# A change to a kernel

A Trainium2 kernel in Tile for eight cores. Each change is traced through the code before it is run; then its result is given, and at the end why.

## The inputs

From the reference program:

~~~python
D_MODEL = 1024
BATCH = 1
SEQ = 1024
DEPTH = 2
N_MIXERS = 2
N_LAYERS_A = (DEPTH + N_MIXERS - 1) // N_MIXERS
N_LAYERS_B = DEPTH // N_MIXERS
LRU_WIDTH = D_MODEL
LRU_HEADS = 4
LRU_HEAD_DIM = LRU_WIDTH // LRU_HEADS
CONV_WIDTH = 4
LRU_C = 8.0
MIN_RAD = 0.9
MAX_RAD = 0.999
POOL_WINDOWS = (2, 4, 8, 16)
POOL_GROUPS = len(POOL_WINDOWS)
POOL_GROUP_DIM = D_MODEL // POOL_GROUPS
D_FF = 4 * D_MODEL
N_MOD = 6
EPS = 1e-6
kernel_name = "hybrid_rglru_multiscale_pool_adaln"
_drawn_inputs = setup_float32
def setup_float32(seed: int = 0) -> dict:
    key = jax.random.key(0)
    ks = jax.random.split(key, 26)
    f32 = jnp.float32
    nrm = lambda k, shape, s: (jax.random.normal(k, shape, f32) * s)
    d, w, hd, na, nb = D_MODEL, LRU_WIDTH, LRU_HEAD_DIM, N_LAYERS_A, N_LAYERS_B
    rad = jnp.sqrt(jax.random.uniform(ks[15], (na, w), f32, MIN_RAD ** 2, MAX_RAD ** 2))
    return {
        "x": nrm(ks[0], (BATCH, SEQ, d), 1.0),
        "c": nrm(ks[1], (BATCH, d), 1.0),
        "w_mod": nrm(ks[2], (DEPTH, d, N_MOD * d), 0.5 * d ** -0.5),
        "b_mod": nrm(ks[3], (DEPTH, N_MOD * d), 0.02),
        "norm_mix_g": 1.0 + nrm(ks[4], (DEPTH, d), 0.05),
        "norm_ffn_g": 1.0 + nrm(ks[5], (DEPTH, d), 0.05),
        "lru_w_y": nrm(ks[6], (na, d, w), d ** -0.5),
        "lru_b_y": nrm(ks[7], (na, w), 0.02),
        "lru_w_in": nrm(ks[8], (na, d, w), d ** -0.5),
        "lru_b_in": nrm(ks[9], (na, w), 0.02),
        "lru_conv_w": nrm(ks[10], (na, CONV_WIDTH, w), CONV_WIDTH ** -0.5),
        "lru_conv_b": nrm(ks[11], (na, w), 0.02),
        "lru_w_a": nrm(ks[12], (na, LRU_HEADS, hd, hd), hd ** -0.5),
        "lru_b_a": nrm(ks[13], (na, LRU_HEADS, hd), 0.02),
        "lru_w_x": nrm(ks[14], (na, LRU_HEADS, hd, hd), hd ** -0.5),
        "lru_b_x": nrm(ks[16], (na, LRU_HEADS, hd), 0.02),
        "lru_lambda": jnp.log(rad) - jnp.log1p(-rad),
        "lru_w_out": nrm(ks[17], (na, w, d), w ** -0.5),
        "lru_b_out": nrm(ks[18], (na, d), 0.02),
        "pool_w": nrm(ks[19], (nb, POOL_GROUPS, POOL_GROUP_DIM, POOL_GROUP_DIM), POOL_GROUP_DIM ** -0.5),
        "pool_scale": 1.0 + nrm(ks[20], (nb, d), 0.1),
        "ffn_w1": nrm(ks[21], (DEPTH, d, D_FF), d ** -0.5),
        "ffn_w2": nrm(ks[22], (DEPTH, D_FF, d), D_FF ** -0.5),
        "final_norm_g": 1.0 + nrm(ks[23], (d,), 0.05),
    }
def setup_float32(seed=0):
    import zlib
    import numpy as np
    out = dict(_drawn_inputs(seed))
    spreads = {}
    factors = {'norm_mix_g': 3.223,
     'lru_b_y': 8.0,
     'lru_b_in': 5.359,
     'lru_conv_b': 5.288,
     'lru_b_a': 8.0,
     'lru_b_x': 8.0,
     'lru_b_out': 8.0,
     'norm_ffn_g': 3.31,
     'pool_scale': 3.232}
    for name, (base, spread) in spreads.items():
        noise = np.random.default_rng([zlib.crc32(name.encode()), seed]).standard_normal(out[name].shape)
        drawn = base * np.exp(spread * noise) if base else spread * noise
        out[name] = __import__('jax').numpy.asarray(drawn.astype(out[name].dtype))
    for name, factor in factors.items():
        out[name] = (out[name] * factor).astype(out[name].dtype)
    return out
def setup_inputs():
    return {k: jnp.asarray(v).astype(jnp.bfloat16) for k, v in setup_float32(0).items()}
~~~

## The kernel

This version passes the check below. Parts that the changes do not touch are left out, as marked.

~~~python
import numpy as np
import ml_dtypes
from concourse import mybir
import concourse.bass as bass
from concourse.libnrt import get_dma_mask_from_physical, logical_to_physical_core_id, PhysicalAddress
F32 = mybir.dt.float32
BF = mybir.dt.bfloat16
ALU = mybir.AluOpType
ACT = mybir.ActivationFunctionType
EPS = 1e-6
WINS = (2, 4, 8, 16)
def input_shard_spec():
# ... lines 13 to 22 left out
def _tables():
# ... lines 24 to 31 left out
    for r in range(8):
# ... lines 33 to 39 left out
        for g, w in enumerate(WINS):
# ... lines 41 to 43 left out
            else:
                first[r, :, g, :16] = band[:, g, :16]
                tt = np.arange(16)[:, None] - 16
                first[r, :16, g, 16:] = ((tt > th - w)) / float(w)
    return cst, band.astype(ml_dtypes.bfloat16), first.astype(ml_dtypes.bfloat16)
def kernel(tc, ins, outs):
    nc = tc.nc
    out = outs[0]
    POOL = mybir.EngineType.Pool
# ... lines 53 to 57 left out
    pid = nc.sync.partition_id()
    gpid = nc.gpsimd.partition_id()
    from contextlib import ExitStack
    es = ExitStack()
    with es:
        cp = es.enter_context(tc.sbuf_pool(name="cp", bufs=1))
        wp = es.enter_context(tc.sbuf_pool(name="wp", bufs=3))
# ... lines 65 to 68 left out
        V, S, G, PE = nc.vector, nc.scalar, nc.gpsimd, nc.tensor
        def mm(name="mm"):
            return pp.tile([128, 512], F32, name=name, tag="mm")
        def sm(name="sm"):
            return ps.tile([128, 512], F32, name=name, tag="sm")
        def T(shape, dt, name, tag=None):
            return cp.tile(shape, dt, name=name, tag=tag or name)
        SYNC = mybir.DependencyInfo(mybir.DependencyClass.Sync, mybir.DependencyReason.DATA)
        issued = []
        pace = [4]
        def load(dst, src):
            i = nc.sync.dma_start(out=dst, in_=src)
            if len(issued) >= pace[0]:
                tc.add_manual_dep(i.ins, issued[-pace[0]], SYNC, reason="load pacing")
            issued.append(i.ins.name)
            return i
        def load_split(dst, src, n):
            k = dst.shape[1] // n
            for i in range(n):
                load(dst[:, i * k:(i + 1) * k], src[:, i * k:(i + 1) * k])
        rows1 = T([8, 256], F32, "rows1")
# ... lines 90 to 96 stand in the diff
                        pattern=[[-1, 128]], channel_multiplier=1)
        dum = T([128, 1], F32, "dum")
        V.memset(dum[:], 1.0)
        ones = T([128, 128], BF, "ones")
        V.memset(ones[:], 1.0)
        def table(func):
            S.activation(dum[:], dum[:], func)
        lamr = T([4, 128], BF, "lamr")
        S.dma_start(out=lamr[:], in_=ins["lru_lambda"].rearrange("l (t p) -> (l t) p", p=128))
        crow = T([8, 128], BF, "crow")
        nc.sync.dma_start(out=crow[:], in_=ins["c"][0, :].rearrange("(t p) -> t p", p=128))
        wm1 = T([128, 8, 256], BF, "wm1")
        wmv = ins["w_mod"].rearrange("l (k p) e -> l p k e", p=128)
        for i in range(2):
            load(wm1[:, 4 * i:4 * i + 4, :], wmv[0, :, 4 * i:4 * i + 4, bass.ds(pid * 256, 256)])
        gmr = T([16, 128], BF, "gmr")
        nc.sync.dma_start(out=gmr[:], in_=ins["norm_mix_g"].rearrange("l (t p) -> (l t) p", p=128))
        xtt = T([128, 2, 1024], BF, "xtt")
# ... lines 115 to 125 stand in the diff
        prmB = T([44, 128], BF, "prmB")
        def rows_load(tile, srcs):
            a = 0
            for n, src in srcs:
                G.dma_start(out=tile[a:a + n, :], in_=src)
                a += n
# ... lines 132 to 152 stand in the diff
            w1[l] = wp.tile([128, 8, 2048], BF, name=f"w1_{l}", tag="wff")
# ... lines 154 to 170 stand in the diff
        def warm(n):
            w_ = sm("warm")
# ... lines 173 to 179 stand in the diff
            rows_load(prmA, (
                (4, ins["lru_b_in"].rearrange("l (t p) -> (l t) p", p=128)),
                (16, ins["lru_conv_w"].rearrange("l k (t p) -> (l k t) p", p=128)),
                (4, ins["lru_conv_b"].rearrange("l (t p) -> (l t) p", p=128)),
            ))
            epst = T([128, 1], F32, "epst")
            V.memset(epst[:], EPS)
            table(ACT.Tanh)
            cth = T([8, 128], F32, "cth")
            S.activation(cth[:], crow[:], ACT.Tanh, scale=0.5)
            la = T([4, 128], F32, "la")
            cs = T([8, 128], F32, "cs")
# ... lines 192 to 204 left out
            m1ps = sm("m1ps")
# ... lines 206 to 210 left out
            V.tensor_scalar(lw[:], le[:], 1.0, 1.0, ALU.add, ALU.subtract)
            lz = T([4, 128], F32, "lz")
            V.tensor_scalar(lz[:], lw[:], 0.0, None, ALU.is_equal)
            V.tensor_tensor(lw[:], lw[:], lz[:], ALU.add)
            V.reciprocal(lw[:], lw[:])
            V.tensor_tensor(lw[:], lw[:], le[:], ALU.mult)
            V.tensor_tensor(ll[:], ll[:], lz[:], ALU.add)
            ss = [T([128, 1], F32, f"ss{i}") for i in range(3)]
            rs = [T([128, 1], F32, f"rs{i}") for i in range(3)]
# ... lines 220 to 226 stand in the diff
                (4, ins["lru_b_a"].rearrange("l h (t p) -> (l h t) p", p=128)),
                (4, ins["lru_b_x"].rearrange("l h (t p) -> (l h t) p", p=128)),
                (4, ins["lru_b_y"].rearrange("l (t p) -> (l t) p", p=128)),
                (16, ins["norm_ffn_g"].rearrange("l (t p) -> (l t) p", p=128)),
                (8, ins["lru_b_out"].rearrange("l (t p) -> (l t) p", p=128)),
                (8, ins["pool_scale"].rearrange("l (t p) -> (l t) p", p=128)),
            ))
            htx = mm("htx")
# ... lines 235 to 248 left out
            xTb = T([128, 8, 256], BF, "xTb")
# ... lines 250 to 294 left out
            hT = T([128, 8, 260], BF, "hT")
# ... lines 296 to 324 left out
            ygp = []
            def wy_mm(f):
                p_ = mm("yg")
# ... lines 328 to 332 left out
            PB = T([128, 44], F32, "PB")
# ... lines 334 to 341 left out
            def conv(f):
                p_ = sm("cv")
# ... lines 344 to 352 left out
            av = thr
            tl = T([128, 4, 256], F32, "tl")
            uu = thi
            snd = T([128, 8], F32, "snd")
            def gate(f):
                hh, jt = f // 2, f % 2
                p_ = mm("gate")
                for g, w in enumerate((wa, wx)):
                    for it in range(2):
                        PE.matmul(p_[:, g * 256:g * 256 + 256], lhsT=w[:, 2 * hh + it, jt * 128:(jt + 1) * 128],
# ... lines 363 to 368 stand in the diff
                hs_ = slice(2 * hh, 2 * hh + 2)
                S.activation(tl[:, hs_, :], thr[:, hs_, :], ACT.Tanh, scale=-0.5)
                S.activation(av[:, hs_, :], thr[:, hs_, :], ACT.Exp)
            def head_u(hh):
                hs_ = slice(2 * hh, 2 * hh + 2)
                V.scalar_tensor_tensor(out=uu[:, hs_, :], in0=av[:, hs_, :], scalar=1.0, in1=uu[:, hs_, :], op0=ALU.add, op1=ALU.mult)
            for f in range(3):
# ... lines 376 to 390 stand in the diff
                mp = sm("mp")
                for q in range(n):
                    for k in range(8):
                        PE.matmul(mp[:, q:q + 1], lhsT=wmm[:, k, (q0 + q) * 128:(q0 + q + 1) * 128], rhs=condT[:, k:k + 1], start=k == 0, stop=k == 7)
                return mp
            def mod_rows(q0, n, bias, rows, sem, mp):
# ... lines 397 to 402 stand in the diff
                PE.transpose(mt[0:n, 0:128], ms[:], idf[:])
                mr = T([n, 128], F32, f"mr{q0}")
                V.tensor_tensor(mr[:], mt[0:n, 0:128], bias[:], ALU.add)
                inc = cc.remote_dma_broadcast_einops(rows[:], mr[:], remote_sem=sem, repeat="R q p -> S (R q) p")
                cc.wait_inc(sem, inc, acquire=[rows[:]])
            for hh in range(2):
                S.activation(tl[:, 2 * hh:2 * hh + 2, :], tl[:, 2 * hh:2 * hh + 2, :], ACT.Sqrt)
            mod_rows(0, 4, bm2, rows2, sems[2], mod_mm(0, 4))
            warm(46)
            head_u(1)
            G.tensor_tensor(uu[:, 1, :], uu[:, 1, :], tl[:, 1, :], ALU.mult)
            G.tensor_tensor(uu[:, 3, :], uu[:, 3, :], tl[:, 3, :], ALU.mult)
            V.tensor_tensor(uu[:, 0, :], uu[:, 0, :], tl[:, 0, :], ALU.mult)
            G.tensor_tensor(uu[:, 2, :], uu[:, 2, :], tl[:, 2, :], ALU.mult)
            for f in (0, 1, 3, 2):
                V.tensor_tensor_scan(tl[:, f, :], av[:, f, :], uu[:, f, :], 0.0, ALU.mult, ALU.add)
            V.tensor_copy(snd[:, 4:8].unsqueeze(2), tl[:, :, 255:256])
# ... lines 420 to 431 stand in the diff
            zh = T([16, 1024], BF, "zh")
            ev = T([128, 8, 1024], BF, "ev", tag="ev")
            mp2 = sm("mp2")
            PE.transpose(mp2[:, 0:32], rows2[:], idf[0:32, 0:32])
            warm(20)
            mt2 = T([128, 32], F32, "mt2")
            V.tensor_copy(mt2[:], mp2[:, 0:32])
            gtm0, shf0, scf0, gtf0 = (mt2[:, 8 * i:8 * i + 8] for i in range(4))
            Af = [T([128, 8], F32, f"Af{l}") for l in range(2)]
            shb = [T([128, 8], BF, f"shb{l}") for l in range(2)]
            def ffn_mod(l, sc, sh):
                V.scalar_tensor_tensor(out=Af[l][:], in0=sc, scalar=1.0, in1=PB[:, 12 + 8 * l:20 + 8 * l], op0=ALU.add, op1=ALU.mult)
                V.tensor_copy(shb[l][:], sh)
# ... lines 445 to 456 stand in the diff
            def cb(a, b):
                return cst[:, a:b].unsqueeze(1).broadcast_to([128, 4, 8])
            V.tensor_tensor(Am[:], pbv[:, 0:4, :], cb(0, 8), ALU.mult)
            V.tensor_tensor(Am[:], Am[:], cb(8, 16), ALU.add)
            V.tensor_tensor(Em[:], pbv[:, 4:8, :], cb(16, 24), ALU.mult)
            hin = T([128, 4, 8], F32, "hin")
            V.tensor_tensor_scan(hin[:].rearrange("p q r -> p (q r)"), Am[:].rearrange("p q r -> p (q r)"),
# ... lines 464 to 472 stand in the diff
                pa = PhysicalAddress.from_phys(peer)
                mask = get_dma_mask_from_physical(int(arm), peer)
                parts = [(dst, src, mask)]
                if int(arm) == 127:
                    low = mask & -mask
                    while bin(low).count("1") < 8:
                        low |= (mask & ~low) & -(mask & ~low)
                    h_ = dst.shape[0] // 2
                    parts = [(dst[0:h_], src[0:h_], low), (dst[h_:2 * h_], src[h_:2 * h_], mask & ~low)]
                for d_, s_, m_ in parts:
                    cc.remote_dma(d_, s_, remote_sem=sem, pid=pa.pnc, routing_id=pa.rid, dma_engine_mask=m_)
            def pair_send(dst, src, sem):
                for arm in tc.SwitchCoreId([POOL], n=128):
                    sibling(arm, dst, src, sem)
# ... lines 487 to 493 stand in the diff
                    PE.matmul(wps[d // 2][:, (d % 2) * 256:(d % 2) * 256 + 256], lhsT=wout[:, f, d * 128:(d + 1) * 128],
                              rhs=yv[:, f, :], start=(f == 0 and d % 2 == 0), stop=f == 3, skip_group_check=True)
            x1 = T([128, 8, 256], F32, "x1")
# ... lines 497 to 510 stand in the diff
            warm(14)
# ... lines 512 to 526 stand in the diff
                grp = [mm("up") for _ in range(NG)]
                stp = sm("stp")
                def stat(k):
                    PE.matmul(stp[:, 0:256], lhsT=ones[:], rhs=sqb[:, k, :], start=k == 0, stop=k == 7)
                pend = []
                def second():
# ... lines 533 to 539 left out
                def evac(f, p_):
                    S.copy(cv[l][:, f:f + 1], p_[:, 256:257])
                    t_ = rot.tile([128, 256], BF, name="t_", tag="t_", bufs=3)
                    V.scalar_tensor_tensor(out=t_[:], in0=s_[:], scalar=cv[l][:, f:f + 1], in1=p_[:, 0:256], op0=ALU.mult, op1=ALU.add)
                    second()
                    pend.append((f, t_))
                for k in range(8):
                    for f in range(NG):
                        PE.matmul(grp[f][:, 0:257], lhsT=w1[l][:, k, f * 128:(f + 1) * 128], rhs=xA[:, k, 0:257], start=k == 0, stop=k == 7)
                    if k >= 3 and k < 7:
# ... lines 550 to 555 stand in the diff
                    evac(f, grp[f])
                for f in range(NG, 16):
                    p_ = mm("up2")
                    for k in range(8):
                        PE.matmul(p_[:, 0:257], lhsT=w1[l][:, k, f * 128:(f + 1) * 128], rhs=xA[:, k, 0:257], start=k == 0, stop=k == 7)
                    evac(f, p_)
# ... lines 562 to 564 left out
                return mse
        gbc = T([128, 1024], BF, "gbc", tag="xh")
        bandG = T([128, 4, 256], BF, "bandG", tag="xn1")
        bandA = T([128, 4, 256], BF, "bandA", tag="xn2")
        bfx = T([128, 4, 32], BF, "bfx")
        wpl = T([128, 8, 256], BF, "wpl")
        load(gbc[:], ins["final_norm_g"][:].partition_broadcast(128))
# ... lines 572 to 587 stand in the diff
            mt3 = T([128, 48], F32, "mt3")
            shm1, scm1, gtm1, shf1, scf1, gtf1 = (mt3[:, 8 * i:8 * i + 8] for i in range(6))
            A1 = T([128, 8], F32, "A1")
            gs1 = T([128, 8], F32, "gs1")
            wpA = wpl
            g_hi = T([48, 128], BF, "g_hi", tag="prmB")
            g_lo = T([48, 128], BF, "g_lo", tag="prmA")
            def layer1_mod(f):
                if f == 6:
                    mod_rows(4, 6, bm3, rows3, cc.sems[18], mp1)
                if f != 13:
                    return
                mp3 = sm("mp3")
                PE.transpose(mp3[:, 0:48], rows3[:], idf[0:48, 0:48])
                V.tensor_copy(mt3[:], mp3[:, 0:48])
                ffn_mod(1, scf1, shf1)
                V.tensor_copy(g_hi[:], rows3[:])
                V.tensor_tensor(g_lo[:], rows3[:], g_hi[:], ALU.subtract)
                V.scalar_tensor_tensor(out=A1[:], in0=scm1, scalar=1.0, in1=gm[:, 8:16], op0=ALU.add, op1=ALU.mult)
                V.tensor_tensor(gs1[:], gtm1, PB[:, 36:44], ALU.mult)
# ... lines 608 to 614 stand in the diff
            xb2 = T([128, 8, 256], BF, "xb2", tag="dg")
            x2 = x1
            def arrive(ds):
                for d in ds:
                    V.tensor_tensor(xb2[:, d, :], x1[:, d, :], qr_f[:, d, :], ALU.add)
                    S.activation(sqb[:, d, :], xb2[:, d, :], ACT.Square)
            def arrive2(ds):
                for d in ds:
                    V.tensor_tensor(x2[:, d, :], x1[:, d, :], qr_f[:, d, :], ALU.add)
            pieces = ((0, 1), (2, 3), (4, 5), (6,), (7,))
            for i, ds in enumerate(pieces):
                p_ = mm("dn")
                for a, d in enumerate(ds):
                    for f in range(16):
                        PE.matmul(p_[:, a * 256:a * 256 + 256], lhsT=w2[0][:, f, d * 128:(d + 1) * 128],
                                  rhs=us[:, f, :], start=f == 0, stop=f == 15)
                sl = slice(ds[0], ds[-1] + 1)
                for a, d in enumerate(ds):
                    V.scalar_tensor_tensor(out=qf[:, d, :], in0=p_[:, a * 256:a * 256 + 256], scalar=gtf0[:, d:d + 1], in1=r2[:], op0=ALU.mult, op1=ALU.mult)
                pair_send(qr_f[:, sl, :], qf[:, sl, :], sf[i])
                for d in ds:
                    (V if i > 2 else G).tensor_tensor(x1[:, d, :], x1[:, d, :], qf[:, d, :], ALU.add)
                if i < 2:
# ... lines 638 to 645 stand in the diff
            zps = [[mm("z") for _ in range(2)] for _ in range(2)]
            def zmm(g):
                for tt in range(2):
                    for i in range(2):
                        PE.matmul(zps[tt][g // 2][:, (g % 2) * 256:(g % 2) * 256 + 256], lhsT=xb2[:, 2 * g + i, tt * 128:(tt + 1) * 128],
# ... lines 651 to 653 left out
            def sstm(ds):
# ... lines 655 to 663 left out
            gtb = T([128, 1024], F32, "gtb", tag="tl")
            for half in range(2):
                gp = mm("gp")
                for t in range(4):
                    R = 40 + 4 * half + t
                    for i, part in enumerate((g_hi, g_lo)):
                        PE.matmul(gp[:, t * 128:(t + 1) * 128], lhsT=idb[0:48, R:R + 1].broadcast_to([48, 128]), rhs=part[:], start=i == 0, stop=i == 1)
                gps.append(gp)
            rst = T([128, 2], F32, "rst")
            V.tensor_scalar(rst[:], sst[:, 0:2], 1.0 / 1024, EPS, ALU.mult, ALU.add)
# ... lines 674 to 684 stand in the diff
            for arm in tc.SwitchCoreId([POOL], n=128):
                r = arm.logical % 8
                tgt = logical_to_physical_core_id(arm.logical - r + (r + 2) % 8, arm.node_id_4)
                pa = PhysicalAddress.from_phys(tgt)
                cc.remote_dma(zh[:], zs[1][112:128, :], remote_sem=sz, pid=pa.pnc, routing_id=pa.rid,
                              dma_engine_mask=get_dma_mask_from_physical(int(arm), tgt))
                src = logical_to_physical_core_id(arm.logical - r + (r + 6) % 8, arm.node_id_4)
# ... lines 692 to 726 stand in the diff
            def token_major(f):
# ... lines 728 to 737 stand in the diff
                    tt = f - 9
                    tp = sm("tp")
                    tpb = tp[:].bitcast(BF)
                    for d in range(8):
                        PE.transpose(tpb[:, d * 128:(d + 1) * 128], x3b[:, d, tt * 128:(tt + 1) * 128], idb[:])
                    S.copy(xtm[:, tt, :], tpb[:])
            ffn_up(1, token_major)
            q1 = T([128, 2, 1024], BF, "q1", tag="hT")
            x4 = [T([128, 1024], F32, "x4a", tag="xTb"), T([128, 1024], F32, "x4b", tag="dg")]
            fo = T([128, 2, 1024], BF, "fo", tag="xtt")
# ... lines 748 to 774 stand in the diff
                S.activation(fo[:, tt, 0:512], x4[tt][:, 0:512], ACT.Copy, scale=fr[:, tt:tt + 1])
                V.scalar_tensor_tensor(out=fo[:, tt, 512:1024], in0=x4[tt][:, 512:1024], scalar=fr[:, tt:tt + 1], in1=gbc[:, 512:1024], op0=ALU.mult, op1=ALU.mult)
                for arm in tc.SwitchCoreId([POOL], n=128):
                    r = arm.logical % 8
                    phys = [logical_to_physical_core_id(arm.logical - r + q, arm.node_id_4) for q in range(8)]
                    pa = PhysicalAddress.from_phys(phys[0])
                    j, h = r // 2, r % 2
                    pr = slice(64 * h, 64 * h + 64)
                    if r:
                        cc.remote_dma(ev[pr, 2 * j + tt, :], fo[pr, tt, :], remote_sem=sg[4 * tt + j], pid=pa.pnc, routing_id=pa.rid,
                                      dma_engine_mask=get_dma_mask_from_physical(int(arm), phys[0]))
                    else:
# ... lines 787 to 793 stand in the diff
~~~

## The check

Each version is built for the chip and then run in the instruction-level simulator with its race detector on. The run must end, and the outputs must be finite and agree with the reference within bounds. A version can fail by a data race, a semaphore race, a deadlock, NaN or inf, wrong values, a read of memory that it has not written, or a refusal by the build. The simulator fills memory that was never written with NaN and refuses most reads of bytes that still belong to an earlier tile. Tile gives a tile its slot at its first write; tiles of one tag take their slots in the order in which the code first writes them, while other ready work may be reordered; a deadlock over slots is found when the kernel is built.

## Change 1, to the kernel above

~~~diff
--- before.py
+++ after.py
@@ -90,7 +90,7 @@
         rows2 = T([32, 128], F32, "rows2")
         rows3 = T([48, 128], F32, "rows3")
         pfx = T([64, 128], F32, "pfx")
-        qr_m = T([128, 8, 256], BF, "qr_m")
+        qr_m = [T([128, 4, 256], BF, f"qr_m{i}") for i in range(2)]
         idf = T([128, 128], F32, "idf")
         G.memset(idf[:], 0.0)
         G.affine_select(out=idf[:], in_=idf[:], compare_op=ALU.not_equal, fill=1.0, base=0,
@@ -115,11 +115,11 @@
         xt = [xtt[:, i] for i in range(2)]
         xh = T([4, 1024], BF, "xh")
         gbase = (gpid // 2) * 256
+        bm1 = T([1, 256], BF, "bm1")
+        G.dma_start(out=bm1[:], in_=ins["b_mod"][0:1, bass.ds(gpid * 256, 256)])
         for i in range(2):
             G.dma_start(out=xt[i], in_=ins["x"][0, bass.ds(gbase + i * 128, 128), :])
         G.dma_start(out=xh[:], in_=ins["x"][0, bass.ds((gbase + 1020) % 1024, 4), :])
-        bm1 = T([1, 256], BF, "bm1")
-        nc.sync.dma_start(out=bm1[:], in_=ins["b_mod"][0:1, bass.ds(pid * 256, 256)])
         cst = T([128, 32], F32, "cst")
         nc.sync.dma_start(out=cst[:], in_=cst_d[bass.ds(pid, 1), :, :].rearrange("r p c -> (r p) c"))
         prmA = T([24, 128], BF, "prmA")
@@ -132,21 +132,8 @@
         wyin = T([128, 2, 8, 512], BF, "wyin", tag="ev")
         win = wyin[:, 0]
         wy = wyin[:, 1]
-        load_split(win, ins["lru_w_in"][0].rearrange("(k p) f -> p k f", p=128), 4)
-        wax = T([128, 2, 4, 256], BF, "wax")
-        wa, wx = wax[:, 0], wax[:, 1]
-        load(wa, ins["lru_w_a"][0].rearrange("h (i p) j -> p (h i) j", p=128))
-        load(wx, ins["lru_w_x"][0].rearrange("h (i p) j -> p (h i) j", p=128))
-        load_split(wy, ins["lru_w_y"][0].rearrange("(k p) f -> p k f", p=128), 4)
-        wmm = wp.tile([128, 8, 1280], BF, name="wmm", tag="wff")
-        for i in range(4):
-            load(wmm[:, 2 * i:2 * i + 2, 0:512], wmv[0, :, 2 * i:2 * i + 2, bass.ds(pid * 512 + 2048, 512)])
-        bm2 = T([4, 128], BF, "bm2")
-        bm3 = T([6, 128], BF, "bm3")
-        nc.sync.dma_start(out=bm2[:], in_=ins["b_mod"][0, bass.ds(pid * 512 + 2048, 512)].rearrange("(q p) -> q p", p=128))
-        nc.sync.dma_start(out=bm3[:], in_=ins["b_mod"][1, bass.ds(pid * 768, 768)].rearrange("(q p) -> q p", p=128))
-        wout = T([128, 4, 1024], BF, "wout")
-        load_split(wout, ins["lru_w_out"][0].rearrange("(k p) f -> p k f", p=128), 4)
+        winv = ins["lru_w_in"][0].rearrange("(k p) f -> p k f", p=128)
+        load(win[:, 0:2], winv[:, 0:2])
         w1 = [None, None]
         w2 = [None, None]
         def load_w1(l):
@@ -154,17 +141,13 @@
             v = ins["ffn_w1"][l].rearrange("(k p) f -> p k f", p=128)
             for hf in range(2):
                 for i in range(8):
-                    if l == 1 and hf == 0 and i == 1:
-                        pace[0] = 4
                     load(w1[l][:, i, hf * 1024:(hf + 1) * 1024], v[:, i, hf * 1024:(hf + 1) * 1024])
-        def load_w2(l):
-            w2[l] = wp.tile([128, 16, 1024], BF, name=f"w2_{l}", tag="wff")
-            load_split(w2[l], ins["ffn_w2"][l].rearrange("(k p) f -> p k f", p=128), 16)
-        pace[0] = 3
-        load_w1(0)
-        for i in range(8):
-            load(wmm[:, i, 512:1280], wmv[1, :, i, bass.ds(pid * 768, 768)])
-        load_w2(0)
+        def load_w2(l, lo, hi):
+            if lo == 0:
+                w2[l] = wp.tile([128, 16, 1024], BF, name=f"w2_{l}", tag="wff")
+            v = ins["ffn_w2"][l].rearrange("(k p) f -> p k f", p=128)
+            for i in range(lo, hi):
+                load(w2[l][:, i:i + 1], v[:, i:i + 1])
         idb = T([128, 128], BF, "idb")
         V.tensor_copy(idb[:], idf[:])
         wps0 = [None]
@@ -173,7 +156,7 @@
             for i in range(n):
                 PE.matmul(w_[:, 0:128], lhsT=ones[:], rhs=ones[:], start=True, stop=True)
         with tc.collective(replica_groups=[list(range(8))],
-                           shared_outs=[rows1[:], rows2[:], pfx[:], qr_m[:]],
+                           shared_outs=[rows1[:], rows2[:], pfx[:], qr_m[0][:], qr_m[1][:]],
                            sems=5) as cc0:
             cc = cc0
             sems = list(cc.sems)
@@ -220,7 +203,33 @@
             junk0 = T([128, 1024], BF, "junk0", tag="gl")
             junk1 = T([128, 1024], BF, "junk1", tag="xc")
             mrow = T([1, 256], F32, "mrow")
-            V.tensor_tensor(mrow[:], m1ps[0:1, 0:256], bm1[:], ALU.add)
+            mri = V.tensor_tensor(mrow[:], m1ps[0:1, 0:256], bm1[:], ALU.add)
+            issued.append(mri.ins.name)
+            pace[0] = 1
+            load(win[:, 2:4], winv[:, 2:4])
+            issued.append(mri.ins.name)
+            load(win[:, 4:6], winv[:, 4:6])
+            pace[0] = 4
+            load(win[:, 6:8], winv[:, 6:8])
+            wax = T([128, 2, 4, 256], BF, "wax")
+            wa, wx = wax[:, 0], wax[:, 1]
+            load(wa, ins["lru_w_a"][0].rearrange("h (i p) j -> p (h i) j", p=128))
+            load(wx, ins["lru_w_x"][0].rearrange("h (i p) j -> p (h i) j", p=128))
+            load_split(wy, ins["lru_w_y"][0].rearrange("(k p) f -> p k f", p=128), 4)
+            wmm = wp.tile([128, 8, 1280], BF, name="wmm", tag="wff")
+            for i in range(4):
+                load(wmm[:, 2 * i:2 * i + 2, 0:512], wmv[0, :, 2 * i:2 * i + 2, bass.ds(pid * 512 + 2048, 512)])
+            bm2 = T([4, 128], BF, "bm2")
+            bm3 = T([6, 128], BF, "bm3")
+            nc.sync.dma_start(out=bm2[:], in_=ins["b_mod"][0, bass.ds(pid * 512 + 2048, 512)].rearrange("(q p) -> q p", p=128))
+            nc.sync.dma_start(out=bm3[:], in_=ins["b_mod"][1, bass.ds(pid * 768, 768)].rearrange("(q p) -> q p", p=128))
+            wout = T([128, 4, 1024], BF, "wout")
+            load_split(wout, ins["lru_w_out"][0].rearrange("(k p) f -> p k f", p=128), 4)
+            pace[0] = 3
+            load_w1(0)
+            for i in range(8):
+                load(wmm[:, i, 512:1280], wmv[1, :, i, bass.ds(pid * 768, 768)])
+            load_w2(0, 0, 4)
             inc = cc.remote_dma_broadcast_einops(rows1[:], mrow[:], remote_sem=sems[0], repeat="R p f -> S (R p) f")
             cc.wait_inc(sems[0], inc, acquire=[rows1[:]])
             rows_load(prmB, (
@@ -363,6 +372,7 @@
                                   rhs=xc[:, 2 * hh + it, :], start=it == 0, stop=it == 1)
                 S.activation(thr[:, f, :], p_[:, 0:256], ACT.Tanh, bias=bah[:, f:f + 1], scale=0.5, accum_out=thsum[:, f:f + 1])
                 S.activation(thi[:, f, :], p_[:, 256:512], ACT.Tanh, bias=bah[:, 4 + f:5 + f], scale=0.5)
+            def gate_v(f):
                 V.tensor_scalar(thr[:, f, :], thr[:, f, :], 1.0, k2[:, f:f + 1], ALU.add, ALU.mult)
                 V.scalar_tensor_tensor(out=uu[:, f, :], in0=thi[:, f, :], scalar=1.0, in1=xc[:, f, :], op0=ALU.add, op1=ALU.mult)
             def head(hh):
@@ -376,15 +386,26 @@
                 conv(f)
             gate(0)
             conv(3)
+            gate_v(0)
             gate(1)
+            gate_v(1)
             gate(2)
+            gate_v(2)
             head(0)
             gate(3)
+            gate_v(3)
             head(1)
             ts_ = T([128, 4], F32, "ts_")
             V.scalar_tensor_tensor(out=ts_[:], in0=thsum[:], scalar=256.0, in1=k2[:], op0=ALU.add, op1=ALU.mult)
             S.activation(snd[:, 0:4], ts_[:], ACT.Exp)
             head_u(0)
+            zcol = T([128, 1], F32, "zcol")
+            G.memset(zcol[:], 0.0)
+            P_ = T([128, 4, 256], BF, "P_", tag="xn1")
+            def prods(f):
+                V.tensor_tensor_scan(P_[:, f, :], av[:, f, :], zcol[:].broadcast_to([128, 256]), 1.0, ALU.mult, ALU.add)
+            prods(0)
+            prods(1)
             for f in range(4):
                 wy_mm(f)
             def mod_mm(q0, n):
@@ -397,6 +418,7 @@
                 if q0 == 0:
                     ms = T([128, n], F32, f"ms{q0}")
                     V.tensor_copy(ms[:], mp[:, 0:n])
+                    prods(2)
                 else:
                     ms = mp
                 mt = sm("mt")
@@ -420,12 +442,15 @@
             pt = sm("pt")
             PE.transpose(pt[0:8, 0:128], snd[:], idf[:])
             prow = T([8, 128], F32, "prow")
+            gl = T([128, 4, 256], BF, "gl", tag="gl")
+            for f in range(4):
+                S.activation(gl[:, f, :], ygp[f][:, 0:256], ACT.Gelu_apprx_tanh, bias=PB[:, 8 + f:9 + f])
+            V.tensor_tensor(tl[:, 0, :], tl[:, 0, :], gl[:, 0, :], ALU.mult)
             V.tensor_copy(prow[:], pt[0:8, 0:128])
             inc = cc.remote_dma_broadcast_einops(pfx[:], prow[:], remote_sem=sems[1], repeat="R q p -> S (R q) p")
             cc.wait_inc(sems[1], inc, acquire=[pfx[:]])
-            gl = T([128, 4, 256], BF, "gl", tag="gl")
             for f in range(4):
-                S.activation(gl[:, f, :], ygp[f][:, 0:256], ACT.Gelu_apprx_tanh, bias=PB[:, 8 + f:9 + f])
+                G.tensor_tensor(P_[:, f, :], P_[:, f, :], gl[:, f, :], ALU.mult)
             table(ACT.Sqrt)
             qr_f = T([128, 8, 256], BF, "qr_f", tag="xtt")
             qr_l = T([128, 2, 1024], BF, "qr_l", tag="wm1")
@@ -445,12 +470,17 @@
             ffn_mod(0, scf0, shf0)
             gbo = T([128, 8], F32, "gbo")
             V.scalar_tensor_tensor(out=gbo[:], in0=gtm0, scalar=0.5, in1=PB[:, 28:36], op0=ALU.mult, op1=ALU.mult)
+            gth = T([128, 8], F32, "gth")
+            V.tensor_scalar(gth[:], gtm0, 0.5, None, ALU.mult)
+            prods(3)
+            for f in range(1, 4):
+                V.tensor_tensor(tl[:, f, :], tl[:, f, :], gl[:, f, :], ALU.mult)
             for i in range(4):
                 G.memset(ev[:, 2 * i:2 * i + 2, :].bitcast(F32), 0.0)
             G.memset(qr_l[:].bitcast(F32), 0.0)
             pb = sm("pb")
             PE.transpose(pb[:, 0:64], pfx[:], idf[0:64, 0:64])
-            warm(40)
+            warm(16)
             pbv = pb[:, 0:64].rearrange("p (r q) -> p q r", q=8)
             Am = T([128, 4, 8], F32, "Am")
             Em = T([128, 4, 8], F32, "Em")
@@ -464,9 +494,8 @@
                                  Em[:].rearrange("p q r -> p (q r)"), 0.0, ALU.mult, ALU.add)
             yv = T([128, 4, 256], BF, "yv", tag="xn0")
             def yvf(f):
-                V.scalar_tensor_tensor(out=yv[:, f, :], in0=tl[:, f, :], scalar=0.5, in1=gl[:, f, :], op0=ALU.mult, op1=ALU.mult)
+                V.scalar_tensor_tensor(out=yv[:, f, :], in0=P_[:, f, :], scalar=hin[:, f, 7:8], in1=tl[:, f, :], op0=ALU.mult, op1=ALU.add)
             for f in range(4):
-                V.tensor_tensor_scan(tl[:, f, :], av[:, f, :], uu[:, f, :], hin[:, f, 7:8], ALU.mult, ALU.add)
                 yvf(f)
             def sibling(arm, dst, src, sem):
                 peer = int(arm) ^ 1
@@ -487,7 +516,8 @@
                 cc.wait_inc(sem, 16, acquire=[dst])
             xA = T([128, 8, 258], BF, "xA", tag="thr")
             sqb = T([128, 8, 256], BF, "sqb", tag="thi")
-            qm = T([128, 8, 256], BF, "qm", tag="hT")
+            qmt = T([128, 8, 256], BF, "qm", tag="hT")
+            qm = qmt
             wps = [mm("wo") for _ in range(4)]
             for f in range(4):
                 for d in range(8):
@@ -497,14 +527,14 @@
             def qmd(d):
                 src = wps[d // 2][:, (d % 2) * 256:(d % 2) * 256 + 256]
                 if d % 4 < 2:
-                    S.activation(qm[:, d, :], src, ACT.Identity, scale=gtm0[:, d:d + 1], bias=gbo[:, d:d + 1])
+                    S.activation(qm[:, d, :], src, ACT.Identity, scale=gth[:, d:d + 1], bias=gbo[:, d:d + 1])
                 else:
-                    V.tensor_scalar(qm[:, d, :], src, gtm0[:, d:d + 1], gbo[:, d:d + 1], ALU.mult, ALU.add)
+                    V.tensor_scalar(qm[:, d, :], src, gth[:, d:d + 1], gbo[:, d:d + 1], ALU.mult, ALU.add)
             for half in range(2):
                 for d in range(4 * half, 4 * half + 4):
                     qmd(d)
                 sl = slice(4 * half, 4 * half + 4)
-                pair_send(qr_m[:, sl, :], qm[:, sl, :], sems[3 + half])
+                pair_send(qr_m[half][:], qm[:, sl, :], sems[3 + half])
             mp1p = mod_mm(4, 6)
             mp1 = T([128, 6], F32, "mp1")
             S.copy(mp1[:], mp1p[:, 0:6])
@@ -512,15 +542,16 @@
             V.tensor_copy(xA[:, :, 256:257], shb[0][:].unsqueeze(2))
             def norm_x(d, l):
                 S.activation(xA[:, d, 0:256], x1[:, d, :], ACT.Copy, scale=Af[l][:, d:d + 1])
-            def norm_sq(d):
+            def norm_sq(d, c=0):
                 if d < 3:
-                    G.tensor_tensor(sqb[:, d, :], x1[:, d, :], x1[:, d, :], ALU.mult)
+                    G.tensor_tensor(sqb[:, d, c:256], x1[:, d, c:256], x1[:, d, c:256], ALU.mult)
                 elif d < 5:
-                    V.tensor_tensor(sqb[:, d, :], x1[:, d, :], x1[:, d, :], ALU.mult)
+                    V.tensor_tensor(sqb[:, d, c:256], x1[:, d, c:256], x1[:, d, c:256], ALU.mult)
                 else:
-                    S.activation(sqb[:, d, :], x1[:, d, :], ACT.Square)
+                    S.activation(sqb[:, d, c:256], x1[:, d, c:256], ACT.Square)
             us = T([128, 16, 256], BF, "us", tag="wout")
             cv = [T([128, 16], F32, f"cv{l}") for l in range(2)]
+            mses = [None]
             def ffn_up(l, extra=None):
                 s_ = rot.tile([128, 256], F32, name="s_", tag="s_", bufs=1)
                 NG = 5
@@ -550,6 +581,7 @@
                         stat(2 * k - 6)
                         stat(2 * k - 5)
                 mse = rot.tile([128, 256], F32, name="mse", tag="mse", bufs=1)
+                mses[0] = mse
                 V.tensor_scalar(mse[:], stp[:, 0:256], 1.0 / 1024, EPS, ALU.mult, ALU.add)
                 S.activation(s_[:], mse[:], ACT.Sqrt)
                 for f in range(NG):
@@ -572,16 +604,22 @@
         load(bandG[:], band_d[:, :, :])
         load(bfx[:], first_d[bass.ds(pid, 1), :, :, :].rearrange("r p g c -> (r p) g c"))
         load(wpl[:], ins["pool_w"][0].rearrange("g (i p) j -> p (g i) j", p=128))
-        with tc.collective(replica_groups=[list(range(8))], shared_outs=[rows3[:], qr_f[:], qr_l[:], zh[:], ev[:]], sems=19) as cc1:
+        with tc.collective(replica_groups=[list(range(8))], shared_outs=[rows3[:], qr_f[:], qr_l[:], zh[:], ev[:]], sems=20) as cc1:
             cc = cc1
-            sf, sz, sl_, sg = list(cc.sems[0:5]), cc.sems[5], list(cc.sems[6:10]), list(cc.sems[10:18])
+            sf, sz, sl_, sg = list(cc.sems[0:5]), cc.sems[5], list(cc.sems[6:10]) + [cc.sems[19]], list(cc.sems[10:18])
+            G.tensor_tensor(x1[:, 6:8, :], xTb[:, 6:8, :], qm[:, 6:8, :], ALU.add)
+            V.tensor_tensor(x1[:, 0:4, :], xTb[:, 0:4, :], qm[:, 0:4, :], ALU.add)
             for d in range(8):
-                if d % 4 == 0:
-                    V.tensor_tensor(x1[:, d:d + 4, :], xTb[:, d:d + 4, :], qm[:, d:d + 4, :], ALU.add)
-                last = V.tensor_tensor(x1[:, d, :], x1[:, d, :], qr_m[:, d, :], ALU.add)
+                if d == 2:
+                    V.tensor_tensor(x1[:, 4:6, :], xTb[:, 4:6, :], qm[:, 4:6, :], ALU.add)
+                last = V.tensor_tensor(x1[:, d, :], x1[:, d, :], qr_m[d // 4][:, d % 4, :], ALU.add)
                 norm_x(d, 0)
-            issued.append(last.ins.name)
+                if d == 4:
+                    issued.append(last.ins.name)
             pace[0] = 1
+            load_w2(0, 4, 5)
+            pace[0] = 4
+            load_w2(0, 5, 16)
             load_w1(1)
             for d in range(8):
                 norm_sq(d)
@@ -608,7 +646,7 @@
                 G.tensor_copy(bandA[:], bandG[:])
                 G.tensor_copy(bandA[:, :, 0:16], bfx[:, :, 0:16])
             mse = ffn_up(0, layer1_mod)
-            load_w2(1)
+            load_w2(1, 0, 10)
             r2 = rot.tile([128, 256], F32, name="r2", tag="jk", bufs=1)
             V.reciprocal(r2[:], mse[:])
             qf = T([128, 8, 256], BF, "qf", tag="hT")
@@ -638,8 +676,10 @@
                     for d in range(4 * i, 4 * i + 4):
                         S.activation(wpA[:, d, :], wpl[:, d, :], ACT.Copy, scale=A1[:, d:d + 1])
                 if i:
+                    if i == 4:
+                        arrive2(pieces[2])
                     arrive(pieces[i - 1])
-                    if i < 4:
+                    if i < 3:
                         arrive2(pieces[i - 1])
             sst = sm("sst")
             gps = []
@@ -674,11 +714,9 @@
             S.activation(rst[:], rst[:], ACT.Sqrt)
             V.reciprocal(rst[:], rst[:])
             zs = [T([128, 1024], BF, f"zs{tt}", tag=("xr", "xc")[tt]) for tt in range(2)]
-            for g in range(4):
-                cs_ = slice(g * 256, g * 256 + 256)
-                po_ = slice((g % 2) * 256, (g % 2) * 256 + 256)
-                S.activation(zs[1][:, cs_], zps[1][g // 2][:, po_], ACT.Copy, scale=rst[:, 1:2])
-                V.tensor_scalar(zs[0][:, cs_], zps[0][g // 2][:, po_], rst[:, 0:1], None, ALU.mult)
+            for tt in (1, 0):
+                S.activation(zs[tt][:, 0:512], zps[tt][0][:], ACT.Copy, scale=rst[:, tt:tt + 1])
+                V.tensor_scalar(zs[tt][:, 512:1024], zps[tt][1][:], rst[:, tt:tt + 1], None, ALU.mult)
             for half in range(2):
                 S.copy(gtb[:, half * 512:(half + 1) * 512], gps[half][:])
             arrive2((6, 7))
@@ -692,35 +730,43 @@
                 cc.wait_inc(sz, bin(get_dma_mask_from_physical(src, int(arm))).count("1"), acquire=[zh[:]])
             x3 = x1
             pos = []
-            def halo(jp):
-                for a in range(2):
-                    jt = 2 * jp + a
-                    o = a * 256
-                    js = slice(jt * 128, (jt + 1) * 128)
-                    PE.matmul(pos[jp][:, o:o + 16], lhsT=zh[:, js], rhs=bfx[0:16, jp, 16:32], start=False, stop=True, skip_group_check=True)
             for jp in range(4):
                 p_ = mm("po")
                 pos.append(p_)
-                if jp > 1:
-                    halo(jp - 2)
-                for a in range(2):
-                    jt = 2 * jp + a
-                    o = a * 256
-                    js = slice(jt * 128, (jt + 1) * 128)
-                    PE.matmul(p_[:, o:o + 256], lhsT=zs[0][:, js], rhs=bandA[:, jp, :], start=a == 0, stop=True, skip_group_check=True)
-                    PE.matmul(p_[:, o + 128:o + 256], lhsT=zs[1][:, js], rhs=bandG[:, jp, 0:128], start=False, stop=True, skip_group_check=True)
+                for tt in (1, 0):
+                    for a in range(2):
+                        jt = 2 * jp + a
+                        js = slice(jt * 128, (jt + 1) * 128)
+                        if tt:
+                            PE.matmul(p_[:, a * 256 + 128:a * 256 + 256], lhsT=zs[1][:, js], rhs=bandG[:, jp, 0:128], start=a == 0, stop=False, skip_group_check=True)
+                        else:
+                            PE.matmul(p_[:, a * 256:a * 256 + 256], lhsT=zs[0][:, js], rhs=bandA[:, jp, :], start=False, stop=True, skip_group_check=True)
             V.tensor_copy(xA[:, :, 256:257], shb[1][:].unsqueeze(2))
-            for jp in range(4):
-                p_ = pos[jp]
-                if jp == 0:
-                    halo(2)
-                    halo(3)
-                for a in range(2):
-                    d = 2 * jp + a
-                    V.scalar_tensor_tensor(out=x3[:, d, :], in0=p_[:, a * 256:a * 256 + 256], scalar=gs1[:, d:d + 1], in1=x2[:, d, :], op0=ALU.mult, op1=ALU.add)
-                    norm_x(d, 1)
+            hp = sm("hp")
+            warm(10)
+            for jt in range(8):
+                js = slice(jt * 128, (jt + 1) * 128)
+                PE.matmul(hp[:, jt * 16:jt * 16 + 16], lhsT=zs[0][:, js], rhs=bandA[:, jt // 2, 0:16], start=True, stop=False, skip_group_check=True)
+                PE.matmul(hp[:, jt * 16:jt * 16 + 16], lhsT=zh[:, js], rhs=bfx[0:16, jt // 2, 16:32], start=False, stop=True, skip_group_check=True)
+            hq = T([128, 8, 16], F32, "hq")
+            def c8(v):
+                return v.unsqueeze(2).broadcast_to([128, 8, 16])
             for d in range(8):
-                norm_sq(d)
+                xi = V.scalar_tensor_tensor(out=x3[:, d, 16:256], in0=pos[d // 2][:, (d % 2) * 256 + 16:(d % 2) * 256 + 256], scalar=gs1[:, d:d + 1], in1=x2[:, d, 16:256], op0=ALU.mult, op1=ALU.add)
+                if d == 3:
+                    V.tensor_tensor(hq[:], hp[:, 0:128].rearrange("p (d c) -> p d c", c=16), c8(gs1[:]), ALU.mult)
+                    V.tensor_tensor(x3[:, :, 0:16], x2[:, :, 0:16], hq[:], ALU.add)
+                    V.tensor_tensor(xA[:, :, 0:16], x3[:, :, 0:16], c8(Af[1][:]), ALU.mult)
+                    G.tensor_tensor(sqb[:, :, 0:16], x3[:, :, 0:16], x3[:, :, 0:16], ALU.mult)
+                if d == 5:
+                    issued.append(xi.ins.name)
+                S.activation(xA[:, d, 16:256], x3[:, d, 16:256], ACT.Copy, scale=Af[1][:, d:d + 1])
+            for d in range(8):
+                norm_sq(d, 16)
+            pace[0] = 1
+            load_w2(1, 10, 11)
+            pace[0] = 4
+            load_w2(1, 11, 16)
             x3b = T([128, 8, 256], BF, "x3b", tag="hT")
             xtm = T([128, 2, 1024], BF, "xtm", tag="wax")
             rt1 = T([128, 2], F32, "rt1")
@@ -728,10 +774,8 @@
                 if f == 5:
                     st = sm("st")
                     for tt in range(2):
-                        for d in range(8):
-                            PE.matmul(st[:, tt:tt + 1], lhsT=sqb[:, d, tt * 128:(tt + 1) * 128], rhs=ones[:, 0:1], start=d == 0, stop=d == 7)
-                    V.tensor_scalar(rt1[:], st[:, 0:2], 1.0 / 1024, EPS, ALU.mult, ALU.add)
-                    V.reciprocal(rt1[:], rt1[:])
+                        PE.transpose(st[:, tt:tt + 1], mses[0][0:1, tt * 128:(tt + 1) * 128], idf[0:1, 0:1])
+                    V.reciprocal(rt1[:], st[:, 0:2])
                     for d in range(8):
                         S.activation(x3b[:, d, :], x3[:, d, :], ACT.Copy)
                 if f in (9, 10):
@@ -748,27 +792,33 @@
             fs = T([128, 2, 4], F32, "fs")
             fr = T([128, 2], F32, "fr")
             ov = out[0].rearrange("(r p) d -> p r d", p=128)
-            for tt in range(2):
-                V.memset(fs[:, tt, :], 0.0)
-                for half in range(2):
-                    hsl = slice(half * 512, (half + 1) * 512)
-                    p_ = mm("dn1")
-                    for f in range(16):
-                        PE.matmul(p_[:], lhsT=us[:, f, tt * 128:(tt + 1) * 128], rhs=w2[1][:, f, hsl], start=f == 0, stop=f == 15)
-                    V.scalar_tensor_tensor(out=q1[:, tt, hsl], in0=p_[:], scalar=rt1[:, tt:tt + 1], in1=gtb[:, hsl], op0=ALU.mult, op1=ALU.mult)
-                    sem = sl_[2 * tt + half]
-                    for arm in tc.SwitchCoreId([POOL], n=128):
-                        pr = slice(64, 128) if arm.logical % 2 == 0 else slice(0, 64)
-                        sibling(arm, qr_l[pr, tt, hsl], q1[pr, tt, hsl], sem)
-                    cc.wait_inc(sem, 16, acquire=[qr_l[:, tt, hsl]])
-                    V.tensor_tensor(x4[tt][:, hsl], xtm[:, tt, hsl], q1[:, tt, hsl], ALU.add)
-                    for e in range(2):
-                        esl = slice(half * 512 + e * 256, half * 512 + e * 256 + 256)
-                        V.tensor_tensor(x4[tt][:, esl], x4[tt][:, esl], qr_l[:, tt, esl], ALU.add)
-                        jk = T([128, 256], BF, "jkk", tag="cs")
-                        S.activation(jk[:], x4[tt][:, esl], ACT.Square, accum_out=fs[:, tt, 2 * half + e:2 * half + e + 1])
-                    if half == 0:
-                        V.tensor_tensor(x4[tt][:, hsl], x4[tt][:, hsl], gbc[:, hsl], ALU.mult)
+            V.memset(fs[:], 0.0)
+            parts = ((0, 0, 512), (0, 512, 512), (1, 0, 512), (1, 512, 256), (1, 768, 256))
+            def down(i):
+                tt, c0, n = parts[i]
+                sl = slice(c0, c0 + n)
+                p_ = mm("dn1")
+                for f in range(16):
+                    PE.matmul(p_[:, 0:n], lhsT=us[:, f, tt * 128:(tt + 1) * 128], rhs=w2[1][:, f, sl], start=f == 0, stop=f == 15)
+                V.scalar_tensor_tensor(out=q1[:, tt, sl], in0=p_[:, 0:n], scalar=rt1[:, tt:tt + 1], in1=gtb[:, sl], op0=ALU.mult, op1=ALU.mult)
+                for arm in tc.SwitchCoreId([POOL], n=128):
+                    pr = slice(64, 128) if arm.logical % 2 == 0 else slice(0, 64)
+                    sibling(arm, qr_l[pr, tt, sl], q1[pr, tt, sl], sl_[i])
+                cc.wait_inc(sl_[i], 16, acquire=[qr_l[:, tt, sl]])
+            def own(i):
+                tt, c0, n = parts[i]
+                sl = slice(c0, c0 + n)
+                V.tensor_tensor(x4[tt][:, sl], xtm[:, tt, sl], q1[:, tt, sl], ALU.add)
+            def recv(i):
+                tt, c0, n = parts[i]
+                for e in range(c0, c0 + n, 256):
+                    esl = slice(e, e + 256)
+                    V.tensor_tensor(x4[tt][:, esl], x4[tt][:, esl], qr_l[:, tt, esl], ALU.add)
+                    jk = T([128, 256], BF, "jkk", tag="cs")
+                    S.activation(jk[:], x4[tt][:, esl], ACT.Square, accum_out=fs[:, tt, e // 256:e // 256 + 1])
+            def premul(tt):
+                G.tensor_tensor(x4[tt][:, 0:512], x4[tt][:, 0:512], gbc[:, 0:512], ALU.mult)
+            def final(tt):
                 V.reduce_sum(fr[:, tt:tt + 1], fs[:, tt, :], axis=mybir.AxisListType.X)
                 S.activation(fr[:, tt:tt + 1], fr[:, tt:tt + 1], ACT.Sqrt, scale=1.0 / 1024, bias=epst[:])
                 V.reciprocal(fr[:, tt:tt + 1], fr[:, tt:tt + 1])
@@ -787,7 +837,27 @@
                         for q in range(4):
                             n = sum(bin(get_dma_mask_from_physical(phys[2 * q + e], int(arm))).count("1") for e in range(2) if 2 * q + e)
                             cc.wait_inc(sg[4 * tt + q], n, acquire=[ev[:, 2 * q + tt, :]])
-                nc.sync.dma_start(out=ov[0:64, tt, :], in_=fo[0:64, tt, :])
-                nc.sync.dma_start(out=ov[64:128, tt, :], in_=ev[64:128, tt, :])
-                for q in range(1, 4):
-                    nc.sync.dma_start(out=ov[:, 2 * q + tt, :], in_=ev[:, 2 * q + tt, :])
+                with tc.If(pid == 0):
+                    nc.sync.dma_start(out=ov[0:64, tt, :], in_=fo[0:64, tt, :])
+                    nc.sync.dma_start(out=ov[64:128, tt, :], in_=ev[64:128, tt, :])
+                    for q in range(1, 4):
+                        nc.sync.dma_start(out=ov[:, 2 * q + tt, :], in_=ev[:, 2 * q + tt, :])
+            down(0)
+            own(0)
+            down(1)
+            recv(0)
+            premul(0)
+            own(1)
+            down(2)
+            recv(1)
+            final(0)
+            own(2)
+            down(3)
+            own(3)
+            down(4)
+            recv(2)
+            premul(1)
+            own(4)
+            recv(3)
+            recv(4)
+            final(1)
~~~

### Trace

1. Hunks in order.
- `qr_m` becomes two [128,4,256] tiles.
- The `bm1` load moves to the GpSimd queue.
- Weight loads move inside the first collective and are paced on `mri`; `load_w2` takes a range.
- `shared_outs` names both `qr_m` halves.
- `gate_v` is split from `gate`.
- `zcol`, `P_` (tag `xn1`) and `prods(0)`, `prods(1)` are added.
- `prods(2)` goes into `mod_rows`.
- `gl` moves ahead of the prefix broadcast, followed by products into `tl` and `P_`.
- `gth` and `prods(3)` are added, then products of `tl` for f=1..3.
- `yvf` uses `P_`, `hin` and `tl` instead of a second scan; `qmd` uses `gth`.
- `norm_sq` takes a start column, and `mses` is added.
- There are 20 semaphores, and `x1` sums and loads are reordered.
- `arrive2` is rescheduled and `zs` is evacuated by halves.
- The halo gets its own PSUM tile `hp`, and `rt1` comes from `mse`.
- The last stage has five parts, with output under `tc.If(pid == 0)`.

2. `qr_m`: does each index agree? The sends write `qr_m[half][:]`, shape [128,4,256], from `qm[:, sl, :]` of four blocks. The reads use `qr_m[d // 4][:, d % 4, :]`: d=0 gives tile 0 block 0, d=4 tile 1 block 0, d=7 tile 1 block 3. Both halves are in `shared_outs`. Shapes and names agree.

3. Pacing on `mri`. With `pace` 1, `win[:, 2:4]` depends on `issued[-1]`, which is `mri`. `mri` is appended again, so `win[:, 4:6]` depends on it too. With `pace` 4, `win[:, 6:8]` finds issued[-4], the first `mri` entry. `mri` needs `m1ps` and `bm1`; `bm1` is on the GpSimd queue, and the first two pieces of `win` do not feed it in the printed lines. No cycle shows.

4. Tag `wff`, three slots. First writes run `wmm`, `w1_0`, `w2_0`, `w1_1`, `w2_1`, as before. `load_w2(0, 0, 4)` claims the third slot, and `load_w2(0, 4, 5)` and `load_w2(0, 5, 16)` fill blocks 4 to 15 of the same tile, since only `lo == 0` makes a new one. Before `down` of layer 0, blocks 0..15 are written. `w2_1` gets 0..9, 10, and 11..15. Covered.

5. Algebra of the scan split. The old form was h = scan with initial `hin`, and yv = 0.5·h·gl. The new one is yv = P·gl·hin + h0·gl, where P is the running product of `av` and h0 the scan from 0. The 0.5 moves into `gth`; `gbo` keeps its own 0.5. The formula holds provided that every `P_[:, f, :]` is a product already multiplied by `gl`, and every `tl[:, f, :]` likewise.

6. `tl` first. `tl[:, 0, :]` is multiplied by `gl` after the `snd[:, 4:8]` copy, and f=1..3 follow in `for f in range(1, 4)`. Each block is multiplied once, and the copy of column 255 precedes all of them in program order, so the values sent are the unmultiplied ones. Closed for `tl`.

7. `P_`: who writes each block before the multiply by `gl`? The only writer of a fresh product is
`V.tensor_tensor_scan(P_[:, f, :], av[:, f, :], zcol[:].broadcast_to([128, 256]), 1.0, ALU.mult, ALU.add)`.
Calls in program order:
- `prods(0)` and `prods(1)`, after `head_u(0)`.
- `prods(2)`, inside `mod_rows` under `if q0 == 0`, reached by `mod_rows(0, 4, ...)`.
- Then, after `cc.wait_inc(sems[1], inc, acquire=[pfx[:]])`: `for f in range(4): G.tensor_tensor(P_[:, f, :], P_[:, f, :], gl[:, f, :], ALU.mult)`.
- Only later, after `ffn_mod(0, scf0, shf0)`, `gbo` and `gth`: `prods(3)`.

Trips of the GpSimd loop: f=0 reads `P_[:, 0, :]`, written; f=1 written; f=2 written by `mod_rows`; f=3 reads `P_[:, 3, :]`, for which no write has been traced.

8. Could a write of block 3 come earlier by some other way? `P_` is created in this hunk, so code before it cannot name it. Between it and the loop, the printed lines are the `wy_mm` calls, `mod_mm`, `mod_rows`, the `Sqrt` activations, the `uu` products, the scans into `tl`, `snd`, `pt`, `prow`, `gl` and the broadcast. `wy_mm` has left-out lines, but it is defined before `P_` and its uses are PSUM tiles kept in `ygp`; no printed line ties it to `P_`. `mod_rows(4, 6, ...)` runs in layer 1 and has `q0` of 4. No writer of block 3 exists before the loop.

9. Could the scheduler put `prods(3)` ahead of the multiply? Tile builds dependencies from the access history in program order. The multiply reads and writes block 3 first, and `prods(3)` writes the same bytes afterwards, so it is a write after that read and must follow it. Reordering ready work cannot reverse this.

10. What do the bytes hold? `P_` has tag `xn1`, one slot of pool `cp`. An earlier tile of that tag is presumably in left-out lines; either its bytes remain, or the memory was never written. Block 3 is bytes 1536 to 2047 of each partition in `P_`, and no scan has covered them. Both cases are a refused or NaN read, met at GpSimd trip f=3 on every schedule and every core.

11. Later consequence: `prods(3)` overwrites block 3 with the bare product, so `yvf(3)` would add P·hin without `gl`. Even if the stale read were tolerated, the values of channel block 3 would be wrong wherever `hin` is not zero. This is second in order.

12. The remaining places, briefly. In `po`, `start=a == 0` with tt=1 clears the bank's bits first, then the tt=0 matmul overwrites columns with clear bits and adds elsewhere, which agrees with the Trainium skill's PSUM page on `first_mm`. In `hp` each 16-column group is started and finished before the next starts, so clearing the bank's bits harms no open group. `sl_` has five entries (6..9 and 19), one per part. In `st`, a [1,128] row of `mse` transposes to [128,1], and every row of `mse` is equal since the stationary is `ones`. The scan with a bf16 output is not addressed by the Trainium skill as a refusal.

13. Weighing. The certain fault is the GpSimd multiply of `P_[:, 3, :]` ahead of `prods(3)`. It comes in the first collective, before the layer 1 and final stages, and is independent of timing. The missing `gl` factor ranks second. A refusal over the bf16 scan output is possible but unsupported. The forecast is that the simulator stops at a read of memory not written for this tile.

Verdict before the run: it reads memory that it has not written, or goes out of bounds (chance of passing: 3 in 100).

### Result

The version read memory that it had not written, or went out of bounds.

~~~text
concourse.bass_interp.WorkerFailure: Worker process crashed during simulation: 1 (exit code 1), 2 (exit code 1), 3 (exit code 1), 4 (exit code 1), 5 (exit code 1), 6 (exit code 1), 7 (exit code 1), 8 (exit code 1)
Worker 1 raised RuntimeError: Attempt to read data for sbuf tensor P__567 (id: 77) accessed memory that's potentially conflicting with
- xn1_352 (line 75, id: 57)
(The other workers' errors are in this exception's `raised`, and on stderr.)
~~~

## Trying a fix

Step 7 found it: the refused read of `P__567` is the GpSimd trip f=3 on `P_[:, 3, :]`, ahead of `prods(3)`. Those bytes still belong to `xn1_352`, the earlier tile of tag `xn1`. Block 3's multiply by `gl` has to follow its scan.

~~~diff
--- before.py
+++ after.py
@@ -450,5 +450,5 @@
             inc = cc.remote_dma_broadcast_einops(pfx[:], prow[:], remote_sem=sems[1], repeat="R q p -> S (R q) p")
             cc.wait_inc(sems[1], inc, acquire=[pfx[:]])
-            for f in range(4):
+            for f in range(3):
                 G.tensor_tensor(P_[:, f, :], P_[:, f, :], gl[:, f, :], ALU.mult)
             table(ACT.Sqrt)
@@ -474,4 +474,5 @@
             V.tensor_scalar(gth[:], gtm0, 0.5, None, ALU.mult)
             prods(3)
+            G.tensor_tensor(P_[:, 3, :], P_[:, 3, :], gl[:, 3, :], ALU.mult)
             for f in range(1, 4):
                 V.tensor_tensor(tl[:, f, :], tl[:, f, :], gl[:, f, :], ALU.mult)
~~~

Every block of `P_` is now scanned, multiplied once by `gl` and then read by `yvf`, which also removes the missing factor of step 11. No tile, slot or semaphore is added. The remaining risk is a second fault behind the early stop: the reordered loads, the `hp` halo, the [1,128] transposes of `mse` or the five-part last stage. Their printed orders and counts look consistent. Chance of passing: 80 in 100.

The patched version passed the check.

The run confirms the order for block 3: scan, multiply by `gl`, then `yvf(3)`. It tests the patch as a whole, and the patched version was not run on a chip. The patch cures the fault and keeps `prods(3)` where the change put it. It gives up an early place for that one multiply. By the printed code, calling `prods(3)` before an undivided four-trip loop should do as well.

## Why change 1 failed

The check refuses most reads of bytes that still belong to an earlier tile. The message names both tiles but no instruction; the multiply at f = 3 is the only printed read of a `P_` block ahead of its write. Before the change there was no `P_`: one scan into `tl` took `hin` directly.

A chip would be harmed too (not run): the multiply's result on leftover bytes is overwritten by the late scan, so `yvf(3)` adds a prefix term without `gl`.

The trace in hindsight. Step 7 decided it by listing each writer of `P_` against the four Pool trips; steps 9 and 11 also hold. One detail is false: step 8 says that `mod_rows(4, 6, ...)` runs in layer 1, but `mse = ffn_up(0, layer1_mod)` runs it during layer 0's up projection. That is still after the Pool loop and `q0` is still 4, so the step's conclusion stands. Its list of the lines before the loop also omits `head_u(1)` and `warm(46)`, neither of which writes `P_`. The result settles step 10's doubt: the slot held an earlier `xn1` tile, which the step had marked as presumed.

To carry over. When a tile is filled block by block by calls scattered through the code, list the writer of each block and check that it stands before the first read of that block, each trip of a loop counted by itself. A late call is not moved up by the scheduler, because it must follow the read.
